# A change to a kernel

A Trainium2 kernel in raw Bass. Each change is traced through the code before it is run; then its result is given, and at the end why.

## The inputs

From the reference program:

~~~python
D_MODEL = 1024
BATCH = 1
SEQ = 256
DEPTH = 2
D_MIX = D_MODEL
SSD_INNER = D_MIX // 2
SSD_HEAD_DIM = 64
SSD_HEADS = SSD_INNER // SSD_HEAD_DIM
SSD_GROUPS = 2
SSD_STATE = 128
SSD_CONV = 4
SSD_CHUNK = 128
SSD_XBC = SSD_INNER + 2 * SSD_GROUPS * SSD_STATE
POOL_WIDTH = D_MIX // 4
POOL_GROUPS = 4
POOL_GROUP_DIM = POOL_WIDTH // POOL_GROUPS
ATTN_WIDTH = D_MIX - SSD_INNER - POOL_WIDTH
ATTN_HEAD_DIM = 64
ATTN_HEADS = ATTN_WIDTH // ATTN_HEAD_DIM
ROPE_DIM = ATTN_HEAD_DIM // 4
ROPE_THETA = 500000.0
MOBA_BLOCK = 256
MOBA_TOPK = 3
MOBA_QCHUNK = 64
D_FF = 2816
RMS_EPS = 1e-6
OFF_Z = 0
OFF_XBC = OFF_Z + SSD_INNER
OFF_DT = OFF_XBC + SSD_XBC
OFF_POOL = OFF_DT + SSD_HEADS
OFF_Q = OFF_POOL + POOL_WIDTH
OFF_K = OFF_Q + ATTN_WIDTH
OFF_V = OFF_K + ATTN_WIDTH
IN_COLS = OFF_V + ATTN_WIDTH
GRID_W = 64
CTX_LEN = 256
HEAD_DIM = 64
N_HEADS_A = 8
N_KV_A = 2
N_HEADS_B = 8
N_KV_B = 2
G_A = N_HEADS_A // N_KV_A
G_B = N_HEADS_B // N_KV_B
QA = N_HEADS_A * HEAD_DIM
def setup_inputs(seed=0):
    out = dict(first_inputs(seed))
    for name, value in second_inputs(seed + 1).items():
        if name != "x":
            out[name + "_2"] = value
    return out
def setup_inputs(seed=0):
    import zlib
    import numpy as np
    out = dict(_drawn_inputs(seed))
    spreads = {}
    factors = {'conv_b': 4.274,
     'ctx_2': 6.201,
     'ada_b_2': 4.182,
     'norm1_g_2': 3.318,
     'norm2_g_2': 3.616,
     'qnorm_a_2': 8.0,
     'knorm_a_2': 8.0,
     'qnorm_b_2': 8.0,
     'knorm_b_2': 8.0,
     'sink_b_2': 8.0}
    for name, (base, spread) in spreads.items():
        noise = np.random.default_rng([zlib.crc32(name.encode()), seed]).standard_normal(out[name].shape)
        drawn = base * np.exp(spread * noise) if base else spread * noise
        out[name] = jnp.asarray(drawn.astype(out[name].dtype))
    for name, factor in factors.items():
        out[name] = (out[name] * factor).astype(out[name].dtype)
    return out
~~~

## The kernel

This version passes the check below. Parts that the changes do not touch are left out, as marked.

~~~python
from contextlib import ExitStack, contextmanager
import numpy as np
import concourse.bass as bass
from concourse import mybir
F32 = mybir.dt.float32
F32R = mybir.dt.float32r
ACT = mybir.ActivationFunctionType
ALU = mybir.AluOpType
AX = mybir.AxisListType.X
P = 128
S = 256
NT = S // P
D = 1024
KD = D // P
DEPTH = 2
# ... lines 16 to 18 left out
FC = 256
FB = FC // P
N1 = F1 // FC
NX = FE // FC
NM = NE * NX
GC = 512
PIECE = 2048
EPS = 1e-6
# ... lines 27 to 32 left out
TALL = NE - len(CAPS)
MID = TALL - 1
NWIDE = MID
SLOTS = sum(CAPS)
OFFS = tuple(sum(CAPS[:i]) for i in range(len(CAPS)))
LAST = NE - 1
# ... lines 39 to 103 left out
        for turn, label in self.loops:
# ... lines 105 to 109 left out
    def loop(self, engine, label, turns, start=0):
        before = dict(self.count)
# ... lines 112 to 121 left out
    of = {"W": iter([(r, j) for r in range(NWIDE) for j in range(NX)]), "M": iter([(MID, j) for j in range(NX)]),
          "N": iter([(r, j) for r in range(TALL, LAST) for j in range(NX)]), "L": iter([(LAST, j) for j in range(NX)])}
# ... lines 124 to 140 left out
HOME = [n % 3 if n < FIRST else (n - FIRST + 3) % RAWS for n in range(len(PIECES))]
# ... lines 142 to 147 left out
def build(nc, T, out, mods, kept):
    ctx = ExitStack()
    with ctx:
# ... lines 151 to 158 left out
        sem = Sems()
# ... lines 160 to 163 left out
        x_hi, x_lo = sb("x_hi", [P, KD, S], F32R), sb("x_lo", [P, KD, S], F32R)
        ht_hi, ht_lo = sb("ht_hi", [P, FB, S], F32R), sb("ht_lo", [P, FB, S], F32R)
        res = sb("res", [P, NT, D])
        xn = sb("xn", [P, NT, D])
        gbc = sb("gbc", [P, D])
        gcol = sb("gcol", [P, 4, KD])
        sg = sb("sg", [P, NT, FC])
        hb = sb("hb", [P, NT, FC])
        st = sb("st", [P, 2, NT])
        sums = sb("sums", [P, 2, NT, 2])
        xscale = sb("xscale", [P, NT])
        ident = sb("ident", [P, P])
# ... lines 176 to 181 left out
        mod = sb("mod", [P, KD, S])
# ... lines 183 to 188 left out
        def over(name, at, shape, dt=F32):
# ... lines 190 to 204 left out
        psum = ctx.enter_context(nc.psum_tensor("psum", [P, 8, 512], F32))
        Y = psum[:, 0:4, :].rearrange("p (t h) n -> p t (h n)", t=NT)
        TB, MB = psum[:, 6, :], psum[:, 7, :]
        def f(ap):
            return ap.bitcast(F32)
# ... lines 210 to 289 left out
        before, count_to = rpart(0, P), rpart(P, P)
# ... lines 291 to 306 left out
        BH = P // 2
# ... lines 308 to 330 left out
        def turned_x(t, k):
            return psum[:, XT[t][k // 2], (k % 2) * P:(k % 2) * P + P]
# ... lines 333 to 339 left out
        def _(sp):
# ... lines 341 to 383 left out
                    sp.wait_ge(sem["res_ready"], seen("res_ready", ada[2] * 2 * NT))
# ... lines 385 to 400 left out
            def layer(l):
                W = {k: T[k][l] for k in ("ff1_w_gate", "ff1_w_up", "ff1_w_down", "w_in", "w_out",
# ... lines 403 to 476 left out
        def _(pool):
            seen = Seen()
            seen.count["ada_row"] = 2
            M = mods
# ... lines 481 to 516 left out
            def link(ins):
                ins.then_inc(sem["pool_step"], 1)
                pool.wait_ge(sem["pool_step"], seen("pool_step"))
            def gains_in():
                pool.wait_ge(sem["x_lo"], seen("x_lo", KD))
# ... lines 522 to 527 left out
                pool.wait_ge(sem["res_ready"], seen("res_ready", 2 * NT))
                pool.sem_inc(sem["past_wait"], 1)
                pool.dma_start(gbc[:], bc(src)).then_inc(sem["gain_row"], 16)
            def pool_branch(l):
                W = T["pool_w"][l]
# ... lines 533 to 604 left out
            for n in range(2):
                pool.wait_ge(sem["a_done"], UNITS + n + 1)
                for j in range(2):
                    pool.wait_ge(sem[f"raw{j}"], 16 * (UNITS + DEPTH + 2 + n))
# ... lines 609 to 621 left out
        def _(pe):
            seen = Seen()
            seen.count.update({"raw0": 16, "raw1": 16, "split0": 1, "split1": 1, "split2": 1, "x_lo": 8, "ada_acc0": 1, "ada_acc1": 1})
            pe.sem_inc(sem["a_done"], 2)
            pe.sem_inc(sem["d_done"], 1)
            par = [0]
            def mm3(o, xh, xl, wh, wl, start, last):
                pe.matmul(o, xh, wh, start=start, stop=False, skip_group_check=True)
                pe.matmul(o, xh, wl, start=False, stop=False, skip_group_check=True)
                return pe.matmul(o, xl, wh, start=False, stop=last, skip_group_check=True)
            def keep_busy(bank, n):
                for _ in range(n):
                    pe.matmul(bank[:, 0:P], ident[:], ident[:], start=True, stop=True)
            def split_in():
                for j in range(2):
                    pe.wait_ge(sem[f"split{j}"], seen(f"split{j}"))
            def wview(n):
                b = par[0]
                return [w[:, b, :, 0:4 * n].rearrange("p j (k n) -> p j k n", n=n) for w in (a_hi, a_lo)]
            fresh = [0]
            def x_in(k):
                if fresh[0] and (fresh[0] == 1 or k % 2 == 0):
# ... lines 644 to 657 stand in the diff
                    arrived = ("x_lo0", "x_lo")[t]
                    for k in range(KD):
                        pe.wait_ge(sem[arrived], seen(arrived))
                        wh, wl = (w[:, b, :, k * FC:(k + 1) * FC] for w in (a_hi, a_lo))
# ... lines 662 to 669 stand in the diff
            def plain_tok(outs, n, c0=0, w=None, last=True, rows=False, between=None, held=None):
                w = w or n
                wh, wl = held or [[v[:, j] for j in range(2)] for v in wview(n)]
                for t in range(NT):
                    for k in range(KD):
                        x_in(k)
                        if between and t and k == 5:
                            between(0)
                        ins = mm3(outs[t], x_hi[:, k, t * P:(t + 1) * P], x_lo[:, k, t * P:(t + 1) * P],
                                  wh[k // 4][:, k % 4, c0:c0 + w], wl[k // 4][:, k % 4, c0:c0 + w],
                                  k == 0, k == KD - 1)
                    if rows and t == 0:
                        ins.then_inc(sem["y0"], 1)
                if last:
                    ins.then_inc(sem["a_done"], 1)
                    par[0] ^= 0 if held else 1
            def plain_tr(outs, n, last=True):
                wh, wl = wview(n)
# ... lines 688 to 695 left out
                if last:
                    ins.then_inc(sem["a_done"], 1)
# ... lines 698 to 700 left out
            def gate_up():
                split_in()
                b = par[0]
                for t in range(NT):
                    for k in range(KD):
                        x_in(k)
                        wh, wl = (w[:, b, :, k * FC:(k + 1) * FC] for w in (a_hi, a_lo))
# ... lines 708 to 710 left out
                    ins.then_inc(sem["a_done"] if t else sem["gu0"], 1)
                par[0] ^= 1
            def down_half(t, h, weights_hi, weights_lo, hidden_hi, hidden_lo, first, last):
                for b in range(FB):
                    wh, wl = (w[:, b * D + h * 512:b * D + h * 512 + 512] for w in (weights_hi, weights_lo))
# ... lines 716 to 727 left out
                ins.then_inc(sem["d_done"], 1)
            def last_downs(by_tiles):
# ... lines 730 to 741 left out
                down_tile(0, w2_hi, w2_lo, ht2_hi, ht2_lo, False, True).then_inc(sem["y0"], 1)
                down_half(1, 0, d_hi, d_lo, ht_hi, ht_lo, False, False)
                pe.wait_ge(sem["ht"], seen("ht"))
                down_half(1, 0, w2_hi, w2_lo, ht2_hi, ht2_lo, False, True).then_inc(sem["y0"], 1)
                down_half(1, 1, d_hi, d_lo, ht_hi, ht_lo, False, False).then_inc(sem["d_done"], 1)
                if by_tiles:
                    turn_rows(0)
                down_half(1, 1, w2_hi, w2_lo, ht2_hi, ht2_lo, False, True).then_inc(sem["d_done"], 1)
            def first_gate_up():
                for half in range(2):
                    pe.wait_ge(sem[f"split{half}"], seen(f"split{half}"))
                    for t in range(NT):
                        for k in range(4 * half, 4 * half + 4):
                            if t == 0:
                                x_in(k)
                            wh, wl = (w[:, 0, :, k * FC:(k + 1) * FC] for w in (a_hi, a_lo))
# ... lines 758 to 760 left out
                        if half:
                            ins.then_inc(sem["a_done"] if t else sem["gu0"], 1)
                par[0] ^= 1
            def turn_hidden():
                for t in range(NT):
                    pe.wait_ge(sem[f"h{t}"], seen(f"h{t}"))
                    for b in range(FB):
                        ins = pe.transpose(TB[:, b * S + t * P:b * S + (t + 1) * P], hb[:, t, b * P:(b + 1) * P], ident[:])
                ins.then_inc(sem["t_psum"], 1)
            def column_sum(q):
                pe.wait_ge(sem[f"ada_acc{q}"], seen(f"ada_acc{q}"))
                for g in range(4):
# ... lines 773 to 783 stand in the diff
                gate_up(); down(True)
                if ada:
                    column_sum(0)
                turn_hidden()
                with seen.loop(pe, label, (n - 3) // 2 - ada):
                    for q in range(2):
                        gate_up(); down(False)
                        if ada:
                            column_sum(1 - q)
                        turn_hidden()
                if ada:
                    gate_up(); down(False); column_sum(1); turn_hidden()
                    gate_up(); down(False); turn_hidden()
                for _ in range((n - 3) % 2):
                    gate_up(); down(False); turn_hidden()
                gate_up()
                last_downs(next_by_tiles)
# ... lines 801 to 827 left out
            def moe_gather():
# ... lines 829 to 831 left out
                for r in range(TALL, NE):
                    i = r - TALL
                    _, at = tall(r)
                    for t in range(NT):
                        of = twice[:, t].rearrange("p a n -> p (a n)") if r == LAST else onehot[t][:, at]
                        b, o = (6 + i // 2, (i % 2) * S) if i < 4 else (3, 0)
                        ins = pe.transpose(psum[0:summed(r), b, o + t * P:o + (t + 1) * P], of, ident[:])
                for r in range(TALL, NE):
                    rows, at = tall(r)
# ... lines 841 to 850 left out
            def moe_gate_up(c):
# ... lines 852 to 858 left out
                rows, at = (P, None) if r < TALL or r == LAST else tall(r)
                for t in range(2 if r < TALL else 1):
                    if t and c:
                        pe.wait_ge(sem["m_ht"], c)
                    for k in range(KD):
# ... lines 864 to 867 left out
                        wh, wl = (w[:, c % 2, :, k * FC:(k + 1) * FC] for w in (a_hi, a_lo))
                        o = psum[0:rows, banks_of(c)[t], :].rearrange("p (a n) -> p a n", n=FC)
                        if r == LAST or r == MID and t:
                            both = (x_both if r == LAST else b2)[:, k, :]
# ... lines 872 to 882 left out
            def moe_down(c):
# ... lines 884 to 891 left out
                for t in range(2 if r < TALL else 1):
                    for h in range(2):
                        for b in range(FB):
                            wh, wl = (w[c % 2][:, b * D + h * 512:b * D + h * 512 + 512] for w in (down_hi, down_lo))
# ... lines 896 to 966 left out
            def to_x(busy=0, after=5, step=1):
                keep_busy(TB, busy)
                for t in range(NT):
                    pe.wait_ge(sem["xn_ready"], seen("xn_ready"))
                    for k in range(KD):
                        if t and k == KD // 2:
                            pe.wait_ge(sem["xn_ready"], seen("xn_ready"))
                        ins = pe.transpose(psum[:, k // 2, (k % 2) * S + t * P:(k % 2) * S + (t + 1) * P],
                                           xn[:, t, k * P:(k + 1) * P], ident[:])
                        if t and k % 2:
                            ins.then_inc(sem["xt_psum"], 1)
                keep_busy(TB, after)
                fresh[0] = step
            def event(name):
                pe.wait_ge(sem[name], seen(name))
            def mixer():
# ... lines 983 to 996 left out
                def z_tile(t):
                    wh, wl = wview(GC)
# ... lines 999 to 1002 left out
                        ins.then_inc(sem["a_done"], 1)
# ... lines 1004 to 1107 left out
            for l in range(DEPTH):
                if l == 0:
                    to_x(after=18)
                    seen("res_ready", 2 * NT)
                ffn("pe_ff1", N1, True, l == 0, l > 0)
# ... lines 1113 to 1124 stand in the diff
                split_in(); plain_tok([psum[:, b + t, 0:256] for t in range(NT)], 256)
            event("heads_out"); event("heads_out")
            event("roped2")
            for y in range(2):
                for g in range(4):
# ... lines 1130 to 1166 left out
            for p in range(PAIRS):
# ... lines 1168 to 1173 left out
                for v in range(2):
# ... lines 1175 to 1177 left out
                    for j in range(4):
                        ins = pe.transpose(psum[:, 4 + v, j * P:(j + 1) * P], prob2[p % 2][:, v, j * P:(j + 1) * P], ident[:])
                    ins.then_inc(sem["pT2_psum"], 1)
            pe.wait_ge(sem["pT2"], 2 * PAIRS)
            values(PAIRS - 2)
# ... lines 1183 to 1189 stand in the diff
                    event("conv_free")
                split_in(); plain_tr(halves((b, b + 1)), GC)
            fresh[0] = 1
            for c in range(2):
                split_in(); plain_tok([psum[:, 2 * t + c, :] for t in range(NT)], GC, rows=c == 1)
            to_x(14)
            split_in(); plain_tr([TB[0:NE, 0:S]], NE)
# ... lines 1197 to 1202 left out
        def _(act):
            seen = Seen()
            seen.count.update({"a_done": 2, "y_done": 1, "raw0": 16, "raw1": 16})
            par = [0]
            def go(*a, **k):
                return nc.scalar.activation(*a, **k)
            def link(ins):
                ins.then_inc(sem["act_step"], 1)
                act.wait_ge(sem["act_step"], seen("act_step"))
            def event(name):
                act.wait_ge(sem[name], seen(name))
            def unit():
                act.wait_ge(sem["a_done"], seen("a_done"))
            def unit_skip():
                seen("a_done")
            def split_piece(j, n=PIECE, early=0):
                if j == 0:
                    act.wait_ge(sem["a_done"], seen("a_free") - early)
                act.wait_ge(sem[f"raw{j}"], seen(f"raw{j}", 16))
                go(a_hi[:, par[0], j, 0:n], raw[:, j, 0:n], ACT.Copy).then_inc(sem["hi"], 1)
                par[0] ^= j
# ... lines 1224 to 1233 left out
                act.wait_ge(sem["d_done"], seen("d_free"))
# ... lines 1235 to 1256 left out
            def ffn(label, n, nxt, split=False, scaled=False, by_tiles=False):
                period(0, None if split else PIECE, scaled=scaled)
                with seen.loop(act, label, (n - 2) // 2):
                    for _ in range(2):
                        period(1, PIECE, scaled=scaled)
                if n % 2:
                    period(1, PIECE, scaled=scaled)
                period(1, nxt, True, scaled=scaled)
                table(ACT.Sqrt)
                for t in range(NT):
                    at = slice(t * P, (t + 1) * P)
                    event("t_psum")
                    go(ht2_hi[:, :, at], TB.rearrange("p (b s) -> p b s", s=S)[:, :, at], ACT.Copy).then_inc(sem["ht_hi"], 1)
                    if t == 0 and not by_tiles:
                        split_piece(0)
            def table(func):
                c = 1 + (ACT.Sqrt, ACT.Silu, ACT.Exp).index(func)
                go(warm[:, c:c + 1], warm[:, 0:1], func)
            def root(t, width, double):
                go(st[:, 1, t:t + 1], st[:, 0, t:t + 1], ACT.Sqrt, scale=(4.0 if double else 1.0) / width,
                   bias=epsc[:, 1:2] if double else epsc[:, 0:1]).then_inc(sem["root"], 1)
            squared = mod[:].rearrange("p k s -> p (k s)")
            def pre_norm(src=lambda t: res[:, t, :], wait=lambda t: event("res_ready"), tiles=range(NT)):
# ... lines 1280 to 1284 left out
            def squares(src, of, t, h, mean_of, done):
                at = slice(h * GC, (h + 1) * GC)
# ... lines 1287 to 1290 left out
                go(st[:, 1, t:t + 1], sums[:, of, t, 1:2], ACT.Sqrt, bias=sums[:, of, t, 0:1]).then_inc(sem["root"], 1)
            def passage(wait, mean_of=None, piece=False):
                for t in range(NT):
                    if mean_of:
                        for h in range(2):
                            wait(t, h)
                            squares(Y[:, t, :], 1, t, h, mean_of, "squared")
                        sums_root(1, t, "squared")
                    if t == 0:
                        if piece:
                            split_piece(1)
                        event("res_ready")
                        pre_norm(tiles=(0,))
                    else:
                        for h in range(2):
                            event("res_ready")
                            squares(res[:, 1, :], 0, 1, h, D, "squared")
                        sums_root(0, 1, "squared")
            def rows_done(t, h):
# ... lines 1310 to 1315 left out
            def ffn_done(n):
                def wait(t, h):
                    if t == 0 and h == 0:
                        event("y0")
                    elif t and h == 0:
                        event("y0")
                    elif t:
                        act.wait_ge(sem["d_done"], seen("y_done", n))
                return wait
            def to_x(shifted=True):
                event("scale")
                for k in range(KD):
                    if k % 2 == 0:
                        event("xt_psum")
                    both = dict(bias=gcol[:, 1, k:k + 1], scale=gcol[:, 3, k:k + 1])
                    ins = go(x_hi[:, k, :], psum[:, k // 2, (k % 2) * S:(k % 2) * S + S], ACT.Identity, **both)
# ... lines 1332 to 1347 stand in the diff
                    for t in range(NT):
                        squares(Y[:, t, :], 1, t, 0, mean_of, "squared")
                    event("y0")
                else:
                    event("y0")
                    squares(Y[:, 0, :], 1, 0, 0, mean_of, "squared")
                squares(Y[:, 0, :], 1, 0, 1, mean_of, "squared")
                y_root(0, 3 if of_mixer else 2)
# ... lines 1356 to 1361 left out
                wait()
# ... lines 1363 to 1366 left out
                for t in range(NT):
                    event("res_ready"); event("res_ready")
                    go(squared[:, t * D:(t + 1) * D], res[:, t, :], ACT.Square, accum_out=st[:, 0, t:t + 1]).then_inc(sem["act_step"], 1)
# ... lines 1370 to 1372 left out
                go(xscale[:], st[:, 0, :], ACT.Sqrt, scale=1.0 / D, bias=epsc[:, 0:1]).then_inc(sem["root"], 1)
                table(ACT.Silu)
                event("xscale")
            def mixer():
# ... lines 1377 to 1429 left out
                go(xn[:, :, 512:768], MB.rearrange("p (t n) -> p t n", t=NT), ACT.Copy).then_inc(sem["pool_out"], 1)
# ... lines 1431 to 1447 left out
            for l in range(DEPTH):
                if l == 0:
# ... lines 1450 to 1452 left out
                    to_x(False)
                    split_half(1)
                act.wait_ge(sem["consts_in"], 1)
                go(cs[:].rearrange("p k r -> p r k"), small[:, 128:144].rearrange("p (r k) -> p r k", k=KD), ACT.Silu).then_inc(sem["silu_c"], 1)
                ffn("act_ff1", N1, 4 * 8, l > 0, l > 0)
                passage(ffn_done(N1), D / 4, True)
                to_x(False); mixer()
# ... lines 1460 to 1473 stand in the diff
            for t in range(NT):
                for v in range(2):
                    ins = go(q5[:, t, 0, v], heads(psum[:, 4 + t, v * 256:(v + 1) * 256]), ACT.Copy)
            ins.then_inc(sem["heads_out"], 1)
            act.wait_ge(sem["heads_out"], 1)
            qsq3 = qsq.rearrange("p (t n) -> p t n", t=NT)
            go(qsq3[:, :, 0:512], qq[:, :, 0:512], ACT.Square).then_inc(sem["q_out"], 1)
# ... lines 1481 to 1495 left out
            go(qsq3[:, :, 512:1024], qq[:, :, 512:1024], ACT.Square).then_inc(sem["q_out"], 1)
            go(ksq[:, 512:1024], kk[:, 2:4, :].rearrange("p t n -> p (t n)"), ACT.Square).then_inc(sem["squares"], 1)
            event("sum_ready")
            go(rms, rms, ACT.Sqrt, scale=1.0 / 64, bias=epsc[:, 0:1]).then_inc(sem["head_root"], 1)
# ... lines 1500 to 1504 left out
            go(ksq[:, 0:512], kk[:, 0:2, :].rearrange("p t n -> p (t n)"), ACT.Square).then_inc(sem["squares"], 1)
            event("sum_ready")
            go(ctx_rms, ctx_rms, ACT.Sqrt, scale=1.0 / 64, bias=epsc[:, 0:1]).then_inc(sem["head_root"], 1)
# ... lines 1508 to 1510 left out
            go(x_hi[:, 0:4, :], blocks[:, 0:4], ACT.Copy).then_inc(sem["qk_hi2"], 1)
            go(x_hi[:, 4:8, :], blocks[:, 4:8], ACT.Copy).then_inc(sem["qk_hi2"], 1)
            event("qk2_psum")
            go(k_hi, psum[:, 4:6, :], ACT.Copy).then_inc(sem["qk_hi2"], 1)
            def exps(p):
                act.wait_ge(sem["amax"], 4 * DEPTH + p + 1)
                h = heads_of(p)
                for v in range(2):
                    n = 2 * p + v
                    go(prob2[p % 2][:, v, :], psum[:, 2 * (p % 2) + v, :], ACT.Exp, scale=rms[:, h][:, v:v + 1], bias=sm2[:, 1, n:n + 1],
                       accum_out=sm2[:, 2, n:n + 1]).then_inc(sem["probs2"], 1)
# ... lines 1522 to 1532 left out
            def values_out(n, half=None):
                k, q, at = out_of(n, half)
                act.wait_ge(sem["pv2_psum"], 2 * n + (1 if half == 0 else 2))
                go(out_t[64:P, k, q], psum[64:P, 5 if half else 7, at].rearrange("p (g q) -> p g q", q=P), ACT.Copy).then_inc(sem["out_v1"], 1)
            def out_hi(k, done):
                act.wait_ge(sem["out_v1"], done)
                act.wait_ge(sem["out_v0"], done)
                go(x_hi[:, k:k + 2, :], out_t[:, k:k + 2, :], ACT.Copy).then_inc(sem["x_hi"], 2)
# ... lines 1541 to 1551 left out
                    out_hi(p - 11, 2)
            table(ACT.Sqrt)
            for half in range(2):
                values_out(3, half)
                out_hi(4 + 2 * half, 4 + half)
# ... lines 1557 to 1563 stand in the diff
                    split_a()
                unit()
                go(cg, psum[:, 4 + 2 * half:6 + 2 * half, :].rearrange("p b (h s) -> p (b h) s", s=S), ACT.Copy).then_inc(sem["cg"], 1)
                split_a(); unit()
                split_a(); unit()
# ... lines 1569 to 1571 left out
            for k in range(KD):
                go(x_hi[:, k, :], mod[:, k, :], ACT.Copy).then_inc(sem["x_hi"], 1)
# ... lines 1574 to 1582 left out
            def hi(n):
# ... lines 1584 to 1595 left out
                of = raws[HOME[n]]
                if n < 2:
                    to, of = a_hi[:, 0, :, n * D:(n + 1) * D], of.rearrange("p (i n) -> p i n", n=D)
                go(to, of, ACT.Copy).then_inc(sem["m_hi"], 1)
            def gathered2(pair):
                act.wait_ge(sem["m_xg"], pair + 1)
                for k in (2 * pair, 2 * pair + 1):
                    of = psum[:, k // 2, (k % 2) * S:(k % 2) * S + P + BH]
# ... lines 1604 to 1606 left out
            def gathered(k):
                act.wait_ge(sem["m_xg"], KD // 2 + k + 1)
                bank = k % 3
                go(xg_hi[:, k, :], psum[:, bank, 0:PLAIN], ACT.Identity, bias=gcol[:, 1, k:k + 1],
                   scale=gcol[:, 3, k:k + 1])
                go(x_both[:, k, 0:P // 2], psum[:, bank, PLAIN:SLOTS], ACT.Identity, bias=gcol[:, 1, k:k + 1],
                   scale=gcol[:, 3, k:k + 1]).then_inc(sem["m_xg_hi"], 1)
# ... lines 1614 to 1644 left out
            def moe_hidden_hi(c):
                r, j = ORDER[c]
                act.wait_ge(sem["m_turned"], c + 1)
                of = psum[:, banks_of(c)[0], :]
# ... lines 1649 to 1687 left out
        def _(dve):
            seen = Seen()
            seen.count.update({"a_done": 2, "y_done": 1})
            par = [0]
            dve.sem_inc(sem["ada_row"], 2)
            dve.sem_inc(sem["x_lo"], KD)
# ... lines 1694 to 1701 left out
            def link(ins):
                ins.then_inc(sem["dve_step"], 1)
                dve.wait_ge(sem["dve_step"], seen("dve_step"))
            def event(name, n=1):
                dve.wait_ge(sem[name], seen(name, n))
            def unit():
                dve.wait_ge(sem["a_done"], seen("a_done"))
            def unit_skip(n=1):
                seen("a_done", n)
            def split_piece(j, n=PIECE):
                event("hi")
                V.tensor_tensor(a_lo[:, par[0], j, 0:n], raw[:, j, 0:n], f(a_hi[:, par[0], j, 0:n]),
                                ALU.subtract).then_inc(sem[f"split{j}"], 1)
                par[0] ^= j
# ... lines 1716 to 1764 left out
            def ffn(label, n, nxt, scale=None, ada=False, split=False, by_tiles=False):
                s = scale or (lambda u: None)
                period(0, None if split else PIECE, s(0))
                with seen.loop(dve, label, (n - 2) // 2) as i:
                    for q in range(2):
                        period(1, PIECE, s(i * 2 + (1 + q)), q if ada else None)
                if n % 2:
                    period(1, PIECE, s(n - 2))
                period(1, nxt, s(n - 1), last=True)
                for t in range(NT):
                    at = slice(t * P, (t + 1) * P)
                    event("ht_hi")
                    V.tensor_tensor(ht2_lo[:, :, at], TB.rearrange("p (b s) -> p b s", s=S)[:, :, at], f(ht2_hi[:, :, at]),
                                    ALU.subtract).then_inc(sem["ht"], 1)
                    if t == 0 and not by_tiles:
                        split_piece(0)
                unit_skip(n)
            def inverse(t):
                event("root")
                link(V.reciprocal(st[:, 1, t:t + 1], st[:, 1, t:t + 1]))
            def normed_x(t, x):
                for c in (slice(0, D),) if t == 0 else (slice(0, D // 2), slice(D // 2, D)):
                    V.tensor_scalar(xn[:, t, c], x[:, c], st[:, 1, t:t + 1], None, ALU.mult).then_inc(sem["xn_ready"], 1)
# ... lines 1788 to 1791 left out
            def column_scale(n_gain=1, extra=None):
                event("gain", 16 * n_gain)
                if extra:
                    event(extra)
                V.scalar_tensor_tensor(gcol[:, 3, :], gcol[:, 2, :], 1.0, gcol[:, 0, :], ALU.add, ALU.mult).then_inc(sem["scale"], 1)
            def to_x(n_gain=1):
                for pair in range(KD // 2):
                    event("x_hi", 2)
                    for k in (2 * pair, 2 * pair + 1):
                        of = psum[:, k // 2, (k % 2) * S:(k % 2) * S + S]
                        if n_gain < 3:
                            V.scalar_tensor_tensor(x_lo[:, k, :], of, gcol[:, 3, k:k + 1], f(x_hi[:, k, :]),
                                                   ALU.mult, ALU.subtract).then_inc(sem["x_lo"], 1)
                            continue
                        if k % 2 == 0:
                            link(V.tensor_scalar(mod[:, k, :], of, gcol[:, 3, k:k + 1], gcol[:, 1, k:k + 1], ALU.mult, ALU.add))
                        V.tensor_tensor(x_lo[:, k, :], mod[:, k, :], f(x_hi[:, k, :]), ALU.subtract).then_inc(sem["x_lo"], 1)
            def rows_done(t, h):
# ... lines 1810 to 1815 left out
            def ffn_done(n):
                def wait(t, h):
                    if t == 0 and h == 0:
                        event("y0")
                    elif t and h == 0:
                        event("y0")
                    elif t:
                        dve.wait_ge(sem["d_done"], seen("y_done", n))
                return wait
            def first_sum(of, t, done, eps):
                event(done)
                V.tensor_scalar(sums[:, of, t, 0:1], sums[:, of, t, 0:1], eps, None, ALU.add).then_inc(sem["sum_ready"], 1)
            def passage(wait, eps=None, piece=False, n_gain=1):
                event("gain_row", 16)
                column_scale(n_gain)
                for t in range(NT):
                    for h in range(2):
                        at = slice(h * GC, (h + 1) * GC)
                        wait(t, h)
# ... lines 1835 to 1841 left out
                        if not eps:
                            link(ins)
                            V.tensor_tensor(res[:, t, at], res[:, t, at], xn[:, t, at], ALU.add).then_inc(sem["res_ready"], 1)
                    if eps:
                        link(ins)
                        inverse(t)
                        for h in range(2):
                            at = slice(h * GC, (h + 1) * GC)
                            V.scalar_tensor_tensor(res[:, t, at], xn[:, t, at], st[:, 1, t:t + 1], res[:, t, at],
                                                   ALU.mult, ALU.add).then_inc(sem["res_ready"], 1)
                    if t == 0 and piece:
                        split_piece(1)
                first_sum(0, 1, "squared", EPS)
                seen("squared")
# ... lines 1856 to 1866 stand in the diff
                at = slice(h * GC, (h + 1) * GC)
                return V.tensor_tensor(xn[:, t, at], Y[:, t, at], gbc[:, at], ALU.mult)
            def added(t):
                inverse(t)
                for h in range(2):
# ... lines 1872 to 1877 stand in the diff
                if of_mixer:
                    unit()
                    for t in range(NT):
                        first_sum(1, t, "squared", eps)
                        weighted(t, 0)
                    event("y0")
                else:
                    event("y0")
# ... lines 1886 to 1896 left out
                wait()
# ... lines 1898 to 1907 left out
            def by_row(u):
                return lambda t: xscale[:, t:t + 1]
            def mixer():
# ... lines 1911 to 1977 left out
                scale = 64.0 ** -0.5
# ... lines 1979 to 2025 left out
                V.tensor_copy(mark(), epsc[:, 0:1]).then_inc(sem["xn_ready"], 3)
# ... lines 2027 to 2029 left out
                for j in range(2):
                    event("hi")
                    V.tensor_tensor(wo_lo[:, j, :], wo_raw[:, j, :], f(wo_hi[j][:]), ALU.subtract).then_inc(sem[f"split{j}"], 1)
                context_add(1, psum[:, 4, :])
            dve.wait_ge(sem["x_in"], 16)
            V.tensor_copy(mark(), res[:, 0, 0:1]).then_inc(sem["res_ready"], 2 * NT)
# ... lines 2036 to 2038 left out
            for l in range(DEPTH):
                if l == 0:
                    pre_norm()
                    split_half(0)
                    column_scale()
                    to_x()
                    split_half(1)
                dve.wait_ge(sem["consts_in"], 1)
                event("silu_c")
                ffn("dve_ff1", N1, 4 * 8, by_row if l else None, ada=True, split=l > 0)
                passage(ffn_done(N1), 4 * EPS, True)
# ... lines 2050 to 2059 stand in the diff
            def gained(t, y):
                x = kk[:, t, y * P:(y + 1) * P].rearrange("p (h d) -> p h d", d=64)
                return V.tensor_tensor(x, x, qkg[:, 2 + y:3 + y, :].broadcast_to(list(x.shape)), ALU.mult)
            tmp = mod[:].rearrange("p k s -> p (k s)").rearrange("p (i h d) -> p i h d", i=4, d=32)
            def turned(x, t, nh):
# ... lines 2065 to 2067 left out
                    ins = V.tensor_tensor(tmp[:, i, 0:nh], x[:, :, :, side], tb, ALU.mult)
                link(ins)
                V.tensor_tensor(x[:, :, :, 0], tmp[:, 0, 0:nh], tmp[:, 1, 0:nh], ALU.subtract)
                return V.tensor_tensor(x[:, :, :, 1], tmp[:, 2, 0:nh], tmp[:, 3, 0:nh], ALU.add)
            def turned_q(y):
# ... lines 2073 to 2079 stand in the diff
            V.tensor_scalar(nsink, nsink, -1.0, None, ALU.mult)
            V.tensor_copy(band_r[:], band[:])
            V.tensor_copy(ident_r, ident[:]).then_inc(sem["band_r"], 1)
            turned_q(0)
            split_a(4 * 256)
            column_scale(3)
            to_x(3)
# ... lines 2087 to 2091 left out
            V.reduce_sum(rms[:, 40:48], ksq[:, 512:1024].rearrange("p (h d) -> p h d", d=64), AX).then_inc(sem["sum_ready"], 1)
# ... lines 2093 to 2105 left out
            V.reduce_sum(ctx_rms, ksq[:, 0:512].rearrange("p (h d) -> p h d", d=64), AX).then_inc(sem["sum_ready"], 1)
# ... lines 2107 to 2114 left out
            for y in range(2):
                event("qk_hi2")
                V.tensor_tensor(x_lo[:, 4 * y:4 * y + 4, :], blocks[:, 4 * y:4 * y + 4], f(x_hi[:, 4 * y:4 * y + 4, :]),
                                ALU.subtract).then_inc(sem["q_split2"], 1)
            event("qk_hi2")
            V.tensor_tensor(k_lo, psum[:, 4:6, :], f(k_hi), ALU.subtract).then_inc(sem["q_split2"], 1)
            def maxima(p):
                y, t, g = pair_of(p)
                c = slice(2 * p, 2 * p + 2)
                dve.wait_ge(sem["scores"], 4 * DEPTH + p + 1)
# ... lines 2125 to 2132 left out
            def normed(p):
# ... lines 2134 to 2143 left out
            def values_out(n, half=None):
                k, q, at = out_of(n, half)
                dve.wait_ge(sem["pv2_psum"], 2 * n + (1 if half == 0 else 2))
                V.tensor_copy(out_t[0:64, k, q], psum[0:64, 4 if half else 6, at].rearrange("p (g q) -> p g q", q=P)).then_inc(sem["out_v0"], 1)
            def out_lo(k):
                event("x_hi", 2)
                V.tensor_tensor(x_lo[:, k:k + 2, :], out_t[:, k:k + 2, :], f(x_hi[:, k:k + 2, :]), ALU.subtract).then_inc(sem["x_lo"], 2)
            maxima(0)
            for p in range(PAIRS):
# ... lines 2153 to 2155 left out
                if p in (2, 4, 7, 9):
                    split_piece(int(p in (4, 9)))
                if p > 4 and p % 4 == 1:
                    values_out(p // 4 - 1)
                if p in (12, 14):
                    out_lo(p - 12)
            values_out(3, 0)
            out_lo(4)
# ... lines 2164 to 2171 stand in the diff
            V.memset(zT[:, :, S + 1:S + 2], 0.0)
            banks = ((4, 2, 0), (6, 4, 2))
            def blocks4(b):
                return psum[:, b:b + 2, :].rearrange("p b (h s) -> p (b h) s", s=S)
            for half in range(2):
                if half:
                    split_a()
                unit()
# ... lines 2180 to 2202 left out
            for k in range(KD):
                event("x_hi")
                V.tensor_tensor(x_lo[:, k, :], mod[:, k, :], f(x_hi[:, k, :]), ALU.subtract).then_inc(sem["x_lo"], 1)
# ... lines 2206 to 2241 left out
            def piece_lo(n):
# ... lines 2243 to 2245 left out
                of = raws[HOME[n]]
                if n < 2:
                    h, o = (w[:, 0, :, n * D:(n + 1) * D] for w in (a_hi, a_lo))
                    of = of.rearrange("p (i n) -> p i n", n=D)
# ... lines 2250 to 2272 left out
            for t in range(NT):
                for r in range(TALL, NE):
                    rows, at = tall(r)
# ... lines 2276 to 2415 left out
def kernel(**inputs):
# ... lines 2417 to 2425 left out
    T = {}
    for name, a in arrays.items():
        T[name] = nc.dram_tensor(f"in_{name}", a.shape, F32, kind="ExternalInput").ap()
# ... lines 2429 to 2434 left out
~~~

## The check

Each version is built for the chip and then run in the instruction-level simulator with its race detector on. The run must end, and the outputs must be finite and agree with the reference within bounds. A version can fail by a data race, a semaphore race, a deadlock, NaN or inf, wrong values, a read of memory that it has not written, or a refusal by the build. The simulator fills memory that was never written with NaN and refuses most reads of bytes that still belong to an earlier tile.

## Change 1, to the kernel above

~~~diff
--- before.py
+++ after.py
@@ -644,14 +644,28 @@
                     pe.wait_ge(sem["x_lo"], seen("x_lo", fresh[0]))
                 if k == KD - 1:
                     fresh[0] = 0
-            def turn_rows(t):
+            def turn_rows(t, of=res, ready="res_ready"):
                 for k in range(KD):
                     if k % (KD // 2) == 0:
-                        pe.wait_ge(sem["res_ready"], seen("res_ready"))
-                    ins = pe.transpose(turned_x(t, k), res[:, t, k * P:(k + 1) * P], ident[:])
+                        pe.wait_ge(sem[ready], seen(ready))
+                    ins = pe.transpose(turned_x(t, k), of[:, t, k * P:(k + 1) * P], ident[:])
                     if k % 2:
                         ins.then_inc(sem["xt_psum"], 1)
-            def gate_up_by_tiles():
+            def turn_normed(t):
+                turn_rows(t, xn, "xn_ready")
+            def plain_by_tiles(outs, n):
+                wh, wl = wview(n)
+                for t in range(NT):
+                    arrived = ("x_lo0", "x_lo")[t]
+                    for k in range(KD):
+                        pe.wait_ge(sem[arrived], seen(arrived))
+                        ins = mm3(outs[t], x_hi[:, k, t * P:(t + 1) * P], x_lo[:, k, t * P:(t + 1) * P],
+                                  wh[:, k // 4, k % 4, :], wl[:, k // 4, k % 4, :], k == 0, k == KD - 1)
+                    if t == 0:
+                        turn_normed(1)
+                ins.then_inc(sem["a_done"], 1)
+                par[0] ^= 1
+            def gate_up_by_tiles(normed):
                 split_in()
                 b = par[0]
                 for t in range(NT):
@@ -662,8 +676,10 @@
                         ins = mm3(psum[:, 4 + t, :].rearrange("p (a n) -> p a n", n=FC),
                                   x_hi[:, k, t * P:(t + 1) * P], x_lo[:, k, t * P:(t + 1) * P],
                                   wh, wl, k == 0, k == KD - 1)
-                        if t == 0 and k == 5:
+                        if t == 0 and k == 5 and not normed:
                             turn_rows(1)
+                    if t == 0 and normed:
+                        turn_normed(1)
                     ins.then_inc(sem["a_done"] if t else sem["gu0"], 1)
                 par[0] ^= 1
             HELD = [[v.rearrange("p (k n) -> p k n", n=GC) for v in w] for w in ([h[:] for h in wo_hi], [wo_lo[:, j, :] for j in range(2)])]
@@ -773,11 +789,11 @@
                     ins = pe.matmul(MB[32 * g:32 * g + 32, 0:AQ], ones[:].broadcast_to([P, 32]), adaa[:, q, g * AQ:(g + 1) * AQ],
                                     start=True, stop=True)
                 ins.then_inc(sem["ada_sum"], 1)
-            def ffn(label, n, ada=False, halved=False, by_tiles=False, next_by_tiles=False):
+            def ffn(label, n, ada=False, halved=False, by_tiles=False, next_by_tiles=False, normed=False):
                 if halved:
                     first_gate_up()
                 elif by_tiles:
-                    gate_up_by_tiles()
+                    gate_up_by_tiles(normed)
                 else:
                     gate_up()
                 turn_hidden()
@@ -1113,12 +1129,11 @@
                 seen("res_ready", 2 * NT)
                 to_x(16); mixer()
                 ffn("pe_ff2", N1, True, by_tiles=True, next_by_tiles=l + 1 < DEPTH)
-            keep_busy(TB, 16)
-            to_x()
+            turn_normed(0)
             for n, b in enumerate((4, 6, 4)):
                 if n == 2:
                     event("heads_out")
-                split_in(); plain_tok([psum[:, b + t, :] for t in range(NT)], GC)
+                split_in(); (plain_tok if n else plain_by_tiles)([psum[:, b + t, :] for t in range(NT)], GC)
             to_x(after=0)
             event("heads_out")
             for b in (6, 0):
@@ -1183,7 +1198,7 @@
             fresh[0] = 1
             for c in range(2):
                 split_in(); plain_tok([psum[:, 2 * t + c, :] for t in range(NT)], GC, rows=c == 1)
-            to_x(20); ffn("pe_ffn", N1)
+            turn_normed(0); ffn("pe_ffn", N1, by_tiles=True, normed=True)
             to_x(30)
             for c, b in enumerate((4, 2, 0, 6, 4, 2)):
                 if c >= 4:
@@ -1332,16 +1347,66 @@
                     if shifted and k % 2:
                         ins = go(mod[:, k, :], psum[:, k // 2, (k % 2) * S:(k % 2) * S + S], ACT.Identity, **both)
                     ins.then_inc(sem["x_hi"], 1)
-            def x_tile(t, pairs):
+            def x_tile(t, pairs, shifted=False):
+                at = slice(t * P, (t + 1) * P)
                 for pair in pairs:
                     event("xt_psum")
                     for k in (2 * pair, 2 * pair + 1):
-                        go(x_hi[:, k, t * P:(t + 1) * P], turned_x(t, k), ACT.Identity, bias=gcol[:, 1, k:k + 1],
-                           scale=gcol[:, 3, k:k + 1]).then_inc(sem["x_hi"], 1)
+                        both = dict(bias=gcol[:, 1, k:k + 1], scale=gcol[:, 3, k:k + 1])
+                        ins = go(x_hi[:, k, at], turned_x(t, k), ACT.Identity, **both)
+                        if shifted and k % 2:
+                            ins = go(mod[:, k, at], turned_x(t, k), ACT.Identity, **both)
+                        ins.then_inc(sem["x_hi"], 1)
             def y_root(t, n):
                 act.wait_ge(sem["squared"], seen("squared", n))
                 event("sum_ready")
                 go(st[:, 1, t:t + 1], sums[:, 1, t, 1:2], ACT.Sqrt, bias=sums[:, 1, t, 0:1]).then_inc(sem["root"], 1)
+            def x_squares(t, h):
+                event("res_ready")
+                at = slice(h * GC, (h + 1) * GC)
+                go(xn[:, t, at], res[:, t, at], ACT.Square, scale=D ** -0.5, accum_out=sums[:, 0, t, h:h + 1]).then_inc(sem["squared"], 1)
+            def x_root(t, n):
+                act.wait_ge(sem["squared"], seen("squared", n))
+                event("sum_ready")
+                go(st[:, 1, t:t + 1], sums[:, 0, t, 1:2], ACT.Sqrt, bias=sums[:, 0, t, 0:1]).then_inc(sem["root"], 1)
+            def y_squares(t, h, mean_of):
+                go((sg, hb)[h][:].rearrange("p t n -> p (t n)"), Y[:, t, h * GC:(h + 1) * GC], ACT.Square, scale=mean_of ** -0.5,
+                   accum_out=sums[:, 1, t, h:h + 1]).then_inc(sem["squared"], 1)
+            def normed_passage(mean_of, wait):
+                event("y0")
+                for h in range(2):
+                    y_squares(0, h, mean_of)
+                y_root(0, 2)
+                x_squares(0, 0)
+                x_squares(0, 1)
+                x_root(0, 2)
+                split_piece(0)
+                event("y0")
+                y_squares(1, 0, mean_of)
+                event("scale")
+                x_tile(0, range(3), True)
+                wait()
+                y_squares(1, 1, mean_of)
+                x_tile(0, (3,), True)
+                y_root(1, 2)
+                x_squares(1, 0)
+                x_squares(1, 1)
+                x_root(1, 2)
+                x_tile(1, range(4), True)
+                split_piece(1)
+            def added_passage():
+                x_squares(0, 0)
+                x_squares(1, 0)
+                x_squares(0, 1)
+                x_root(0, 3)
+                event("scale")
+                x_tile(0, range(4), True)
+                x_squares(1, 1)
+                x_root(1, 1)
+                split_piece(0)
+                x_tile(1, range(4), True)
+                split_piece(1)
+                table(ACT.Silu)
             def passage_by_tiles(mean_of, wait, of_mixer):
                 if of_mixer:
                     unit()
@@ -1460,14 +1525,13 @@
                 split_piece(0, early=1)
                 split_piece(1)
                 passage_by_tiles(D, unit, True)
-                ffn("act_ff2", N1, PIECE, True, True, l + 1 < DEPTH)
+                ffn("act_ff2", N1, PIECE, True, True, True)
                 if l + 1 < DEPTH:
                     passage_by_tiles(D / 4, lambda: act.wait_ge(sem["d_done"], seen("y_done", N1)), False)
-            passage(ffn_done(N1), D / 4, True)
+            normed_passage(D / 4, lambda: act.wait_ge(sem["d_done"], seen("y_done", N1)))
             q5 = qq.rearrange("p t (y g v d) -> p t y v g d", y=2, v=2, d=64)
             def heads(ap):
                 return ap.rearrange("p (g d) -> p g d", d=64)
-            to_x()
             act.wait_ge(sem["ctx_in"], 16)
             pre_norm(lambda t: ctxr[:, t, :], lambda t: None)
             unit()
@@ -1557,7 +1621,7 @@
             unit()
             split_a()
             unit()
-            passage(None); to_x(); table(ACT.Silu); ffn("act_ffn", N1, PIECE)
+            added_passage(); ffn("act_ffn", N1, PIECE, True)
             passage(None, None, True); to_x()
             for half in range(2):
                 if half:
@@ -1856,11 +1920,18 @@
                 normed_x(0, res[:, 0, :])
                 inverse(1)
                 normed_x(1, res[:, 1, :])
-            def x_tile(t, pairs):
+            def x_tile(t, pairs, shifted=False):
                 done = ("x_lo0", "x_lo")[t]
+                at = slice(t * P, (t + 1) * P)
                 for pair in pairs:
                     event("x_hi", 2)
                     for k in (2 * pair, 2 * pair + 1):
+                        if shifted:
+                            if k % 2 == 0:
+                                link(V.tensor_scalar(mod[:, k, at], turned_x(t, k), gcol[:, 3, k:k + 1], gcol[:, 1, k:k + 1],
+                                                     ALU.mult, ALU.add))
+                            V.tensor_tensor(x_lo[:, k, at], mod[:, k, at], f(x_hi[:, k, at]), ALU.subtract).then_inc(sem[done], 1)
+                            continue
                         V.scalar_tensor_tensor(x_lo[:, k, t * P:(t + 1) * P], turned_x(t, k), gcol[:, 3, k:k + 1],
                                                f(x_hi[:, k, t * P:(t + 1) * P]), ALU.mult, ALU.subtract).then_inc(sem[done], 1)
             def weighted(t, h):
@@ -1872,6 +1943,64 @@
                     at = slice(h * GC, (h + 1) * GC)
                     V.scalar_tensor_tensor(res[:, t, at], xn[:, t, at], st[:, 1, t:t + 1], res[:, t, at],
                                            ALU.mult, ALU.add).then_inc(sem["res_ready"], 1)
+            def halves_normed(t):
+                inverse(t)
+                for h in range(2):
+                    at = slice(h * GC, (h + 1) * GC)
+                    V.tensor_scalar(xn[:, t, at], res[:, t, at], st[:, 1, t:t + 1], None, ALU.mult).then_inc(sem["xn_ready"], 1)
+            def normed_passage(eps, wait):
+                event("gain_row", 16)
+                column_scale(3)
+                event("y0")
+                first_sum(1, 0, "squared", eps)
+                weighted(0, 0)
+                event("squared")
+                link(weighted(0, 1))
+                added(0)
+                first_sum(0, 0, "squared", EPS)
+                seen("squared")
+                halves_normed(0)
+                split_piece(0)
+                event("y0")
+                first_sum(1, 1, "squared", eps)
+                weighted(1, 0)
+                x_tile(0, range(2), True)
+                wait()
+                event("squared")
+                ins = weighted(1, 1)
+                x_tile(0, (2,), True)
+                link(ins)
+                added(1)
+                first_sum(0, 1, "squared", EPS)
+                seen("squared")
+                x_tile(0, (3,), True)
+                halves_normed(1)
+                x_tile(1, range(4), True)
+                split_piece(1)
+            def added_passage():
+                event("gain_row", 16)
+                column_scale(3)
+                unit()
+                def add(t, h):
+                    at = slice(h * GC, (h + 1) * GC)
+                    link(weighted(t, h))
+                    V.tensor_tensor(res[:, t, at], res[:, t, at], xn[:, t, at], ALU.add).then_inc(sem["res_ready"], 1)
+                add(0, 0)
+                add(1, 0)
+                first_sum(0, 0, "squared", EPS)
+                first_sum(0, 1, "squared", EPS)
+                event("y0")
+                add(0, 1)
+                seen("squared", 2)
+                halves_normed(0)
+                x_tile(0, range(2), True)
+                unit()
+                add(1, 1)
+                x_tile(0, range(2, 4), True)
+                halves_normed(1)
+                x_tile(1, range(4), True)
+                split_piece(0)
+                split_piece(1)
             def passage_by_tiles(eps, wait, of_mixer):
                 event("gain_row", 16)
                 column_scale()
@@ -2050,10 +2179,9 @@
                 to_x(); mixer()
                 split_a()
                 passage_by_tiles(EPS, unit, True)
-                ffn("dve_ff2", N1, PIECE, by_row, ada=True, split=True, by_tiles=l + 1 < DEPTH)
+                ffn("dve_ff2", N1, PIECE, by_row, ada=True, split=True, by_tiles=True)
                 if l + 1 < DEPTH:
                     passage_by_tiles(4 * EPS, lambda: dve.wait_ge(sem["d_done"], seen("y_done", N1)), False)
-            passage(ffn_done(N1), 4 * EPS, True, 3)
             def scaled(x, n, c):
                 x = x.rearrange("p t (h d) -> p (t h) d", d=64)
                 return V.tensor_tensor(x, x, rms[:, c:c + n].unsqueeze(2).broadcast_to([P, n, 64]), ALU.mult)
@@ -2073,7 +2201,7 @@
                 event("q_gained")
                 for t in range(NT):
                     link(turned(qq[:, t, y * 512:(y + 1) * 512], t, 8))
-            to_x(3)
+            normed_passage(4 * EPS, lambda: dve.wait_ge(sem["d_done"], seen("y_done", N1)))
             pre_norm(lambda t: ctxr[:, t, :])
             event("att_in", 16 * 10)
             split_a()
@@ -2164,8 +2292,8 @@
             values_out(3, 1)
             out_lo(6)
             split_a()
-            passage(rows_done, n_gain=3)
-            to_x(3); ffn("dve_ffn", N1, PIECE)
+            added_passage()
+            ffn("dve_ffn", N1, PIECE, split=True)
             passage(ffn_done(N1), None, True, 3)
             to_x(3)
             V.memset(zT[:, :, 0:1], 0.0)
~~~

### Trace

1. Diff walk, in order.
 - PE `turn_rows` gains `of`/`ready`. `turn_normed` transposes `xn` on `xn_ready` into `turned_x` banks, with 4 `xt_psum` per tile. `plain_by_tiles` waits `x_lo0`/`x_lo` and writes `outs`. `gate_up_by_tiles(normed)` moves the tile 1 turn after k = 7.
 - PE `ffn` gains `normed`. The last ff2 is followed by `turn_normed(0)`, and the n = 0 unit uses `plain_by_tiles` (banks 4 and 5). `pe_ffn` becomes by tiles.
 - ACT: `x_tile` gains `shifted` (writes `mod` for odd k). `x_squares`, `x_root`, `y_squares` (scratch in `sg`, `hb`), `normed_passage` and `added_passage` are new; `passage` and `to_x` are replaced.
 - DVE: `x_tile` gains `shifted` with `link` for even k. `halves_normed`, `normed_passage` and `added_passage` are new. `ffn` gets `by_tiles=True` for ff2 and `split=True` for `dve_ffn`.

2. `xn_ready` counts. `halves_normed` increments twice per tile, 4 in all. `turn_rows` waits once at k = 0 and once at k = 4, so 4 over two tiles. The replaced `normed_x` gave 1 + 2 and `to_x` took 1 + 2. Both pairs balance.

3. `x_lo`, `x_hi`, `xt_psum`. DVE `x_tile` gives 8 to `x_lo0` (t = 0) and 8 to `x_lo` (t = 1); `plain_by_tiles` takes 8 of each. `x_hi` gets 16 from ACT, and DVE takes 2 for each of 8 pairs. PE gives 4 `xt_psum` per tile and ACT takes one per pair. The pool's `seen("x_lo", KD)` still gets 8 per passage.

4. Does `split_in()` before `plain_by_tiles` deadlock on `split1`, since DVE puts `split_piece(1)` after `x_tile(1, range(4), True)`, which needs the turn inside `plain_by_tiles`? `a_hi` is double-buffered by `par`. `period(0, None if split else PIECE)` skips a split when `split` is set, and the final `period(1, nxt, ...)` carries the next phase's size. So the passage's pieces belong to the following phase's unit 1, while unit 0 was split in the last period. This also fits `added_passage` splitting two pieces together with `split=True`. `split_in` for n = 0 is met by the earlier unit, as far as the printed lines show; the body of `period` is left out.

5. `squared` and `sum_ready` in `normed_passage`. ACT increments, in order: y(0,0)=1, y(0,1)=2, x(0,0)=3, x(0,1)=4, y(1,0)=5, y(1,1)=6, x(1,0)=7, x(1,1)=8. DVE: `first_sum(1, 0` takes 1, `event("squared")` 2, `first_sum(0, 0` 3, `seen` 4, `first_sum(1, 1` 5, event 6, `first_sum(0, 1` 7, `seen` 8. Each `first_sum` touches the `sums` column just written. ACT roots wait for 2, 4, 6 and 8 and take the four `sum_ready`. All agree.

6. Bank collisions on Y. The PSUM page of the Trainium skill says two engines may not touch one bank and quadrant at once, reads included. `weighted(0, 0)` reads bank 0 after squared 1, `weighted(0, 1)` bank 1 after 2, `weighted(1, 0)` bank 2 after 5, `weighted(1, 1)` bank 3 after 6. ACT has left each bank by then.

7. `x_squares` overwrites `xn` as scratch. In `added`, the `res_ready` increment sits on the instruction that reads that `xn` half, and `x_squares` waits for it. `halves_normed` writes `xn` only after `inverse` has waited `root`, which follows the squares. No conflict remains.

8. DVE same-engine dependences inside the shifted `x_tile`. For even k it issues `link(V.tensor_scalar(mod[:, k, at], ...))`, then `V.tensor_tensor(x_lo[:, k, at], mod[:, k, at], ...)` reads those bytes. The Vector engine page of the Trainium skill warns that a DVE read after a DVE write is not made safe by the DRAIN, so the `link` wait has to name the writer.

9. Does the wait always name the writer? `link` is `ins.then_inc(sem["dve_step"], 1)` followed by `dve.wait_ge(sem["dve_step"], seen("dve_step"))`. Take `x_tile(0, range(2), True)` with the count at c: k = 0 increments to c+1 and waits c+1; k = 2 likewise c+2. These are exact.

10. The next stretch is `ins = weighted(1, 1)`, `x_tile(0, (2,), True)`, `link(ins)`. Let the count be c before it.
 - In Python order `weighted(1, 1)` is issued without an increment. Inside `x_tile`, k = 4 attaches +1 to its `tensor_scalar` and emits a wait for c+1.
 - Then `link(ins)` attaches +1 to the already issued `weighted(1, 1)` and emits a wait for c+2.
 - On the DVE queue the order is: `weighted(1, 1)` (+1), wait `x_hi`, `tensor_scalar` into `mod[:, 4, 0:128]` (+1), wait `dve_step` >= c+1, `tensor_tensor` reading `mod[:, 4, 0:128]`, the k = 5 subtraction, wait >= c+2.

11. The queue is in order, so `weighted(1, 1)` finishes first and brings the semaphore to c+1. The wait meant for the `tensor_scalar` is therefore met by the earlier multiply. Could another wait cover it? Between the `tensor_scalar` and the `tensor_tensor` there is only that wait; `event("x_hi", 2)` precedes both and comes from ACT. Nothing orders the write of `mod[:, 4, 0:128]` before its read.

12. Other uses. The final wait for c+2 does cover `weighted(1, 1)` before `added(1)`, and later counts in `normed_passage` are exact again. `x_tile(0, (3,), True)` and `x_tile(1, ...)` have no deferred `link` around them. In `added_passage`, `link(weighted(t, h))` is immediate. The unshifted `x_tile` has no `link`, so only the shifted form makes this deferral unsafe.

13. `added_passage` counts: squares arrive as (0,0), (1,0), (0,1), (1,1). `first_sum` takes 1 and 2 on the matching columns; `x_root(0, 3)` and `x_root(1, 1)` reach 3 and 4. Balanced.

14. Ranking. The steps with balanced counters predict neither a hang nor an unmet wait. The missing order on `mod[:, 4, 0:128]` in DVE `normed_passage` holds on every schedule, because the stolen increment is always earlier on the same queue. The increments come in a fixed order from one engine, so this is an unordered write and read rather than an ambiguous semaphore. The race detector is expected to report a data race there. The left-out owners of `mod`, `sg` and `hb` are not needed for this.

Verdict before the run: it fails with a data race (chance of passing: 5 in 100).

### Result

The version failed with a data race.

~~~text
RaceCondition: Single-core race (core 0)
READ(mod) without proper synchronization with prior op WRITE(mod) which is DVE instruction #1002, but this READ is only synchronized with DVE instructions through #1001.
Prior Instruction I-19889 : DVE TensorScalarPtr wait:S[x_hi]>=94 out=[dt.float32@mod_set+1024:[[2048, 128], [1, 128]]] in=[dt.float32@psum_set:[[4096, 128], [1, 128]], dt.float32@gcol_set+28:[[32, 128], [1, 1]], dt.float32@gcol_set+12:[[32, 128], [1, 1]]] op0=AluOpType.mult reverse0=False op1=AluOpType.add reverse1=False apply_transpose=False is_tensor_scalar_addr=False is_scalar_tensor_tensor=False is_tensor_tensor_scan=False negate_second_output=False  update:S[dve_step]++1
Current Instruction I-19891 : DVE TensorTensor wait:S[dve_step]>=304 out=[dt.float32r@x_lo_set+1024:[[2048, 128], [1, 128]]] in=[dt.float32@mod_set+1024:[[2048, 128], [1, 128]], dt.float32@x_hi_set+1024:[[2048, 128], [1, 128]]] op=AluOpType.subtract  update:S[x_lo0]++1
~~~

## Trying a fix

Steps 10 and 11 found this fault. The message's offset 1024 is 4 * 256, so k = 4: WRITE #1002 is the `tensor_scalar`, and I-19891's wait `dve_step` >= 304 is the c+1, so c = 303. A repair must link `weighted(1, 1)` before `x_tile` issues another link.

~~~diff
--- before.py
+++ after.py
@@ -1968,7 +1968,6 @@
                 wait()
                 event("squared")
-                ins = weighted(1, 1)
+                link(weighted(1, 1))
                 x_tile(0, (2,), True)
-                link(ins)
                 added(1)
                 first_sum(0, 1, "squared", EPS)
~~~

The multiply now takes 304 with its own wait, and the `tensor_scalar` takes 305 with the wait before its reader, so each wait names its writer. The total of `dve_step` is unchanged, and the new wait position depends only on an earlier DVE instruction, so it brings no deadlock. The remaining risk is a second fault hidden behind this one, in the left-out uses of `mod`, `sg` and `hb` or in `added_passage`, which this run may not have reached. Chance of passing: 77 in 100.

The patched version passed the check.

The pass confirms steps 10 and 11, and the patch cures the fault: the `dve_step` waits of `weighted(1, 1)` and of the k = 4 `tensor_scalar` now each guard their own writer. It gives up the overlap of `weighted(1, 1)` with `x_tile(0, (2,), True)`. "A repair must link `weighted(1, 1)` before" is too strong: a separate semaphore for the deferred multiply would also serve. The run reported no second fault; the patched version was not run on a chip.

## Why change 1 failed

The deciding rule comes from the code: `link` is exact only if its waits are counted in the order in which the increments are issued. The unshifted `x_tile` in the passing kernel has no `link`, so a deferred `link` around it could not meet a wait inside it early.

A chip may be exposed too: the Vector engine page of the Trainium skill says the DRAIN does not make a same-engine read after write safe. Its measured stale reads are of other shapes.

The trace in hindsight. Steps 10 and 11 decided it. Step 4 rests on the body of `period`, which is left out. The patched version passed with the counters of steps 2, 3, 5 and 13 unchanged, so in the simulator they raise no fault and the `split_in` question of step 4 ends without a deadlock. The pass also agrees with step 12: the other `link` uses drew no report.

To carry over. When a call that stands between an instruction and its deferred `link` issues its own `link` on the same counter, list the increments in queue order and check that each wait's value can be reached only after the writer it guards.
